# A change to a kernel

A Trainium2 kernel in raw Bass. Each change is traced through the code before it is run; then its result is given, and at the end why.

## The inputs

From the reference program:

~~~python
D_MODEL = 1024
BATCH = 1
SEQ = 128
DEPTH = 2
DEC_BATCH = 1
DEC_SEQ = 128
PAST_LEN = 128
GRID_W = 64
D_RWKV = 512
RWKV_HEAD = 64
N_RWKV_HEADS = D_RWKV // RWKV_HEAD
LORA_W = 64
LORA_A = 64
LORA_G = 128
RWKV_COLS = (D_RWKV, D_RWKV, D_RWKV, LORA_W, LORA_W, LORA_A, LORA_A, LORA_G)
D_RWKV_PROJ = 3 * D_RWKV + 2 * LORA_W + 2 * LORA_A + LORA_G
DECAY_SCALE = math.exp(-0.5)
GN_EPS = 64e-5
D_HYENA = 512
HYENA_ORDER = 2
HYENA_EMB = 33
HYENA_BANDS = (HYENA_EMB - 1) // 2
HYENA_HIDDEN = 64
HYENA_SHORT = 3
HYENA_FAST_DECAY = 0.3
HYENA_SLOW_DECAY = 1.5
HYENA_TARGET = 1e-2
D_HYENA_PROJ = (HYENA_ORDER + 1) * D_HYENA
N_BRANCH = 2
D_IN_PROJ = D_RWKV_PROJ + D_HYENA_PROJ + N_BRANCH * D_MODEL
D_FF = 2816
N_EXPERTS = 8
TOP_K = 2
D_FF_EXPERT = 1408
N_DENSE = (DEPTH + 1) // 2
N_MOE = DEPTH // 2
N_MOD = 6
DEEPNORM_ALPHA = (2 * DEPTH) ** 0.25
DEEPNORM_BETA = (8 * DEPTH) ** -0.25
LN_EPS = 1e-5
POS_BASE = 10000.0
N_KEYS = 48
~~~

The reference program's inputs, by name, type and shape:

~~~text
x_prompt: float32 [1, 128, 1024]
x_sample: float32 [1, 128, 1024]
c: float32 [1, 1024]
state_wkv: float32 [1, 2, 2, 8, 64, 64]
c_ctx: float32 [1024]
w_ada: float32 [2, 1024, 6144]
b_ada: float32 [2, 6144]
w_in: float32 [2, 1024, 5504]
rwkv_mu: float32 [2, 2, 1920]
rwkv_w0: float32 [2, 2, 512]
rwkv_w2: float32 [2, 2, 64, 512]
rwkv_a0: float32 [2, 2, 512]
rwkv_a2: float32 [2, 2, 64, 512]
rwkv_g2: float32 [2, 128, 512]
rwkv_k_k: float32 [2, 512]
rwkv_k_a: float32 [2, 512]
rwkv_r_k: float32 [2, 8, 64]
rwkv_gn_w: float32 [2, 512]
rwkv_gn_b: float32 [2, 512]
hy_conv_w: float32 [2, 3, 1536]
hy_conv_b: float32 [2, 1536]
hy_f1: float32 [2, 33, 64]
hy_fb1: float32 [2, 64]
hy_f2: float32 [2, 64, 64]
hy_fb2: float32 [2, 64]
hy_f3: float32 [2, 64, 2048]
hy_skip: float32 [2, 2, 512]
w_pa: float32 [2, 512, 1024]
w_pb: float32 [2, 512, 1024]
w_o: float32 [2, 1024, 1024]
ln_g: float32 [2, 2, 1024]
ln_b: float32 [2, 2, 1024]
ffn_w_in: float32 [1, 1024, 5632]
ffn_w_out: float32 [1, 2816, 1024]
router_w: float32 [1, 1024, 8]
router_b: float32 [1, 8]
exp_w_in: float32 [1, 8, 1024, 2816]
exp_w_out: float32 [1, 8, 1408, 1024]
~~~

## The kernel

This version passes the check below. Parts that the changes do not touch are left out, as marked.

~~~python
import math
from contextlib import ExitStack
import numpy as np
import concourse.bass as bass
from concourse import mybir
F32 = mybir.dt.float32
F32R = mybir.dt.float32r
I32 = mybir.dt.int32
U8 = mybir.dt.uint8
ALU = mybir.AluOpType
ACT = mybir.ActivationFunctionType
AX = mybir.AxisListType
# ... lines 13 to 15 left out
T = 128
G = 2
TOK = G * T
LAYERS = 2
DR = 512
NH, HD = 8, 64
RB = 15
HB = 12
GB = 16
D_IN = (RB + HB + GB) * P
DECAY_SCALE = math.exp(-0.5)
GN_EPS = 64e-5
LN_EPS = 1e-5
ALPHA = (2 * LAYERS) ** 0.25
D_FF = 2816
FF_E = 1408
NE = 8
WIDE = 3
SMALL = NE - WIDE
ORDER = [0, 1, 3, 4, 5, 6, 7, 2]
CHUNKS = [512, 512, 384]
EMB, HID = 33, 64
RING = 3
ADA = 6 * D // 256
ADA_HEAD = 2 * D // 256
EARLY = ADA_HEAD - 2
ADA_GROUPS = [(0, 0, ADA_HEAD), (0, ADA_HEAD, ADA), (1, 0, ADA_HEAD), (1, ADA_HEAD, ADA)]
TILE = 2048
LEVELS = 7
FIRST_LEVEL, REFINE = 4, 4 + LEVELS
NREF = 2
OUTPUT = REFINE + 1 + 2 * NREF
STEPS = OUTPUT + 2
# ... lines 49 to 54 stand in the diff
ROW_AT, NROW = {}, 0
for _name, _n in ROWS:
    ROW_AT[_name] = NROW
    NROW += _n
def shape_constants():
    i = np.arange(P)
    s, t = i[:, None], i[None, :]
    j = np.arange(T + 1)[None, :]
    tri = np.stack([(s < j) * 1.0 - (s < T // 2), (s >= j) * 1.0 - (s >= T // 2)], 1)
    ang = 2 * np.pi * (s * t % 256) / 256
    nyq = (-1.0) ** i
    cos_a, sin_a = np.cos(ang), np.sin(ang)
    cos_b, sin_b = cos_a.copy(), -sin_a
    cos_b[:, 0] = nyq
    sin_b = sin_b.copy()
    sin_b[:, 0] = nyq
    inv_c, inv_s = 2 * cos_a / 256, -2 * sin_a / 256
    inv_c[0, :] = 1 / 256
    inv_s[0, :] = nyq / 256
    dft = np.stack([cos_a, cos_b, sin_a, sin_b, inv_c, inv_s], 1)
    masks = np.zeros((P, 2, 4, P))
    for d, (strict, incl) in enumerate((((s < t), (s <= t)), ((s > t), (s >= t)))):
        for m, w in enumerate((strict, incl, strict, incl)):
            masks[:, d, m] = w
    level = np.zeros((P, 2, LEVELS, P))
    for lv in range(LEVELS):
        h = 1 << lv
        same = s // (2 * h) == t // (2 * h)
        level[:, 0, lv] = same & ((s // h) % 2 == 0) & ((t // h) % 2 == 1)
        level[:, 1, lv] = same & ((s // h) % 2 == 1) & ((t // h) % 2 == 0)
    lin = np.linspace(0.0, 1.0, T, dtype=np.float32)
    f = np.linspace(1e-4, 15, 16, dtype=np.float32)
    a = np.float32(2 * math.pi / T) * np.arange(T, dtype=np.float32)[:, None] * f
# ... lines 88 to 95 left out
    head = (s // HD == t // HD) * 1.0
    f4 = lambda x: np.ascontiguousarray(x, dtype=np.float32)
    return {"c_ident": f4(np.eye(P)), "c_tri": f4(tri), "c_dft": f4(dft), "c_masks": masks.astype(np.uint8), "c_level": level.astype(np.uint8),
            "c_feats": f4(feats.T), "c_window": f4(np.stack([window, window_b], 1)), "c_pos": f4(pos),
            "c_head": f4(np.stack([head, head / HD], 1)),
            "c_rank": f4(np.broadcast_to(NE - np.arange(NE), (P, NE))),
            "c_moe": f4(np.concatenate([s < t, np.broadcast_to(t + 1.0, (P, P)), np.broadcast_to(np.arange(NE), (P, NE)),
                                        np.ones((P, NE))], 1))}
def group_of(l, j):
    return next(g for g, (m, first, end) in enumerate(ADA_GROUPS) if m == l and first <= j < end)
def group_tiles(g):
    l, first, end = ADA_GROUPS[g]
    return [(l, j) for j in range(first, end)]
def wide(e):
    return e < WIDE
def place(e):
    return ORDER.index(e)
def schedule():
    sched = [("cond",)]
    for j in range(ADA_HEAD):
        sched.append(("ada", 0, j))
        sched += {0: [("bias",)], EARLY - 1: [("consts",), ("params", 0), ("first_turn",), ("row", 0, 0)],
                  EARLY: [("row", 0, 1)]}.get(j, [])
    sched += [("line", 0), ("turn", 0), ("col", 0), ("barrier",)]
    def norm(l, w, turned):
        items = [("gates", l, w), ("resid", l, w, 0), ("z", l, w, 0), ("resid", l, w, 1), ("z", l, w, 1)]
        if turned:
            items += [("ht", *turned, 0), ("ht", *turned, 1), ("ht_done", *turned)]
        return items + [("affine", l, w)]
    sched += [("ht", 0, 0, 0), ("ht", 0, 0, 1), ("ht_done", 0, 0)]
    for l in range(LAYERS):
        sched += [("in", l, i) for i in range(3)] + [("sine", l, 0), ("in", l, 3), ("sine", l, 1), ("in", l, 4), ("keys", l)]
        sched += [("in", l, 5), ("key_norms", l), ("in", l, 6), ("kk_scale", l)]
# ... lines 129 to 139 stand in the diff
            for m, j in [behind.pop(0) for _ in range(gaps[i - 8])]:
# ... lines 141 to 147 stand in the diff
            if piece[0] == "part":
                return piece[3] == 0 and item[0] == "split"
            g = group_of(piece[1], piece[2])
            return item[0] in ("line", "turn", "col") and item[1] < g
        for clock in range(HALF * 9):
            for b in range(8):
                if clock - b * HALF not in CLOCK_OF:
                    continue
                sched.append(("scan", l, b, CLOCK_OF.index(clock - b * HALF)))
                slot += 1
                given += room[CLOCK_OF.index(clock - b * HALF)]
                sched += [item for due, item in pending if due <= slot]
                pending = [(due, item) for due, item in pending if due > slot]
                while given * len(fill) // slots > used:
                    piece, after = fill[used]
                    early = [item for due, item in pending if needed(piece, item)]
                    sched += early
                    pending = [entry for entry in pending if entry[1] not in early]
                    sched.append(piece)
# ... lines 167 to 175 stand in the diff
        if l % 2 == 0:
            sched += [("pair", l, i, 0) for i in range(11)] + [("down", l, 0)]
        else:
            sched += [("router", l)]
            for q, e in enumerate(ORDER):
                before = ORDER[q - 1] if q else 0
                after = ORDER[q + 1] if q + 1 < NE else 0
                if wide(e):
                    for i in range(6):
                        sched.append(("pair", l, i, e))
                        if q == 0:
                            sched.append(("prep", l, i))
                        elif i == 0 and not wide(before):
                            sched.append(("scatter", before))
                    for i in range(6):
                        sched.append(("xdown", l, i, e))
                        if i in (2, 4) and not wide(after):
                            sched.append(("gather", after, i // 2 - 1))
                    continue
                extra = {m: [] for m in range(18)}
                extra[1] += [("silu", e, 0)] + ([] if wide(before) else [("scatter", before)])
                extra[3].append(("hid", e, 0))
                extra[5].append(("silu", e, 1))
                extra[7].append(("hid", e, 1))
                extra[9] += [("silu", e, 2), ("turnh", e, 0)]
                extra[10].append(("turnh", e, 1))
                extra[11].append(("hid", e, 2))
                extra[12].append(("turnh", e, 2))
                if not wide(after):
                    extra[14].append(("gather", after, 0))
                    extra[16].append(("gather", after, 1))
                extra[17].append(("scaled", e))
                for m in range(18):
                    sched += [("stile", l, m, e)] + extra[m]
        sched += norm(l, 1, (l + 1, 0) if l + 1 < LAYERS else None)
    sched.append(("barrier",))
    tiles = []
    for what, *a in sched:
        if what in ("in", "ada") or what == "part" and a[2] == 0:
            tiles.append(("ada" if what == "ada" else "in", a[0], a[1], 0))
        elif what == "conv" and a[1] == 0:
            tiles.append(("in", a[0], 21, 0))
# ... lines 218 to 225 left out
        elif what == "xdown":
            tiles.append(("down", *a))
        elif what == "stile":
            l, m, e = a
            tiles.append((("sg", "su")[m // 2 % 2], l, m // 4 * 2 + m % 2, e) if m < 12 else ("sd", l, m - 12, e))
    return sched, tiles
# ... lines 232 to 237 left out
class Steps:
# ... lines 239 to 243 left out
    def wait_for(self, other, value):
        self.also.append((other, value))
# ... lines 246 to 251 left out
def build(nc, A, y_prompt, y_sample, new_state):
    ctx = ExitStack()
    with ctx:
# ... lines 255 to 327 left out
        LANE, LANES = 6400, 11776 + 2 * (FILL_TO - 14) * TOK
# ... lines 329 to 413 left out
        sched, tiles = schedule()
        NT = len(tiles)
        number = {t: n for n, t in enumerate(tiles)}
# ... lines 417 to 422 left out
        for t in tiles:
            split_no.append(k)
# ... lines 425 to 429 left out
        def split(n):
            return not opening(tiles[n])
        def tile_width(n):
            kind, l, i, e = tiles[n]
            if kind == "in" and i == 7:
                return (KB, P)
            if kind == "ada" or kind == "in":
                return (KB, 256)
            if kind in ("gate", "up"):
                return (KB, 256 if l % 2 == 0 or i < 5 else P)
            if kind in ("pa", "pb"):
                return (4, 512)
            if kind in ("sg", "su"):
                return (4, CHUNKS[i // 2])
            if kind in ("down", "sd") and l % 2 == 1 and i == 5:
                return (1, D)
            return (2, D)
        def half_view(tensor, slot, n, half):
            kind, l, i, e = tiles[n]
            k, w = tile_width(n)
            if kind in ("sg", "su"):
                return tensor[:, slot, half * 1024:half * 1024 + 1024].rearrange("p (k w) -> p k w", k=2)[:, :, 0:w]
            if kind == "sd":
# ... lines 453 to 461 left out
        def tile_source(n, expert=None):
            kind, l, i, e = tiles[n]
            k, w = tile_width(n)
            if kind == "ada":
                src = A["w_ada"][l, :, i * 256:(i + 1) * 256]
            elif kind == "in":
                b = in_blocks(i)[0]
                src = A["w_in"][l, :, b * P:b * P + w]
            elif kind in ("pa", "pb"):
                src = A["w_" + kind][l, :, i * 512:(i + 1) * 512]
            elif kind == "o":
                src = A["w_o"][l, i * 256:(i + 1) * 256, :]
            elif kind in ("gate", "up"):
                half = D_FF if l % 2 == 0 else FF_E
                c = (kind == "up") * half + i * 256
                src = (A["ffn_w_in"][l // 2] if l % 2 == 0 else A["exp_w_in"][l // 2, expert])[:, c:c + w]
            elif kind in ("sg", "su"):
                c = (kind == "su") * FF_E + i // 2 * 512
                src = A["exp_w_in"][l // 2, expert][i % 2 * 512:i % 2 * 512 + 512, c:c + w]
            else:
                src = (A["ffn_w_out"][l // 2] if l % 2 == 0 else A["exp_w_out"][l // 2, expert])[i * 256:i * 256 + k * P, :]
            if kind == "sd" and k == 1:
                return src.rearrange("p (k w) -> p k w", k=2)
            return src.rearrange("(k p) w -> p k w", p=P)
        def in_scan(kind, i):
            return kind == "in" and 8 <= i < FILL_TO
        reader = []
        for kind, l, i, e in tiles:
            ends = kind == "ada" and i + 1 == ADA_GROUPS[group_of(l, i)][2]
            reader.append({"ada": "dve" if ends else None, "in": "act" if i >= 14 else "dve", "gate": "act", "up": "dve"}.get(kind))
        read_no = [sum(r == reader[n] for r in reader[:n + 1]) for n in range(NT)]
        bank_of, last_in_bank = [None] * NT, [None] * NT
        u, held = 0, {}
        for n, (kind, l, i, e) in enumerate(tiles):
# ... lines 496 to 504 stand in the diff
                u += 1
            if reader[n]:
                held[bank_of[n]] = n
        def group_end(g):
            l, first, end = ADA_GROUPS[g]
            return number["ada", l, end - 1, 0]
        pairs = [t[1:] for t in tiles if t[0] == "gate"]
        pair_no = {t: u for u, t in enumerate(pairs)}
        def act_reads_through(l):
            return read_no[max(n for n, t in enumerate(tiles) if t[0] == "gate" and t[1] == l)]
        def dve_reads_through(l):
            return read_no[max(n for n, t in enumerate(tiles) if t[0] == "up" and t[1] == l)]
        def behind_norm(i):
            l, w = divmod(i, 2)
            return number[("o", l, 3, 0) if w == 0 else ("down", l, 10 if l % 2 == 0 else 5, 0 if l % 2 == 0 else ORDER[-1])] + 2
        def moe(n):
            return tiles[n][0] in ("sg", "su", "sd") or tiles[n][0] in ("gate", "up", "down") and tiles[n][1] % 2 == 1
        moe_first = next(n for n in range(NT) if moe(n))
        small_tiles = [n for n in range(NT) if tiles[n][0] in ("sg", "su", "sd")]
        small_no = {n: q for q, n in enumerate(small_tiles)}
        def small_tile(e, m):
            return small_tiles[18 * (e - WIDE) + m]
        def slot_before(n):
            return next(q for q in range(n - 1, -1, -1) if split(q) and split_no[q] == split_no[n] - 2)
        def slot_free(engine, n, half):
            old = slot_before(n)
            if old in small_no and half == 0:
                engine.wait_ge(ev("half_done"), small_no[old] + 1)
            else:
                engine.wait_ge(tile_done, old + 1)
        flat = lambda x: x.rearrange("p a t -> p (a t)")
        act_read = sem("act_read")
        dve_read = sem("dve_read")
        barriers, seen = {}, 0
        for at_, item in enumerate(sched):
            barriers[at_] = seen
            seen += item[0] == "barrier"
        first_of = {}
        for at_, item in enumerate(sched):
            first_of.setdefault(item, at_)
        def barrier_after(item):
            return barriers[first_of[item]] + 1
# ... lines 547 to 549 left out
        def ev(name):
            if name not in E:
                E[name] = sem(name)
            return E[name]
# ... lines 554 to 569 left out
        def _(sp):
            for q, n in enumerate(order):
                if q >= RING:
                    old = order[q - RING]
                    if split(old):
# ... lines 575 to 671 left out
        def _(pe):
            mm = pe.matmul
            def ready(n):
                if split(n):
# ... lines 676 to 679 left out
            def bank_free(n):
                old = last_in_bank[n]
                if old is not None:
                    pe.wait_ge(act_read if reader[old] == "act" else dve_read, read_no[old])
            def product(n, hi, lo, part=0, parts=1):
                kind, l, i, e = tiles[n]
# ... lines 686 to 691 left out
                for b, kb in work[len(work) * part // parts:len(work) * (part + 1) // parts]:
                    out = PS[:, bank_of[n], b * TOK:(b + 1) * TOK]
# ... lines 694 to 715 left out
            def ada(l, j):
# ... lines 717 to 723 left out
                for kb in range(KB):
                    strip = slice(32 * (kb % 4), 32 * (kb % 4) + 32)
                    last = mm(PS[strip, bank_of[n], 0:256], CONDP[:, kb, at_:at_ + 32], w[:, kb, :],
                              start=j == first and kb < 4, stop=j + 1 == end and kb >= 4, skip_group_check=True)
                last.then_inc(tile_done, 1)
            def turn(g):
# ... lines 730 to 733 left out
                for b in range(2):
                    last = mm(PS[:, bank_of[n], 256 + 32 * b:288 + 32 * b], ADAR[:, b * P:(b + 1) * P], SEL[:, :],
# ... lines 736 to 902 left out
            def gn(l, part):
# ... lines 904 to 910 left out
                    pe.wait_ge(ev("gn_dve"), 6 * l + 1)
                    pe.wait_ge(ev("gn_act"), 5 * l + 1)
                    head_rows(TMP, 1, 2).then_inc(ev("gn_ps"), 1)
                elif part == 2:
                    pe.wait_ge(ev("gn_act"), 5 * l + 4)
                    head_sums(TMP3, 0, 6).then_inc(ev("gn_ps"), 1)
                else:
                    pe.wait_ge(ev("gn_dve"), 6 * l + 4)
                    head_spread(2).then_inc(ev("gn_ps"), 1)
            def sine(l, part):
                if part == 0:
                    mm(PS[0:HID, 6, 0:T], F1[:, :], FEATS[:, :], start=True, stop=True).then_inc(ev("filter_ps"), 1)
                else:
                    pe.wait_ge(ev("sines_done"), 2 * l + 1)
                    mm(PS[0:HID, 7, 0:T], F2[:, :], HD1[:, :], start=True, stop=True).then_inc(ev("filter_ps"), 1)
            def filt(l, part):
                if part in (0, 1):
                    if part == 0:
                        pe.wait_ge(f3_in, 32 * (l + 1))
                        pe.wait_ge(ev("sines_done"), 2 * l + 2)
                    else:
                        pe.wait_ge(ev("gn_dve"), 6 * l + 6)
                    for q in range(2):
                        last = mm(PS[:, (4 if part == 0 else 2) + q, :], HD2[:, :], F3[:, 2 * part + q, :], start=True, stop=True)
                    last.then_inc(ev("filter_ps"), 1)
                else:
                    o = part - 2
                    first, third = ((4, 6), (2, 7))[o]
                    pe.wait_ge(ev("filter_dve"), 4 * l + o + 3)
                    if o == 0:
                        pe.wait_ge(ev("gn_dve"), 6 * l + 5)
                    mm(PS[:, first, :], DFT[:, 0, :], HS[:, 2 * o, :], start=True, stop=True)
                    mm(PS[:, first + 1, :], DFT[:, 1, :], HS[:, 2 * o, :], start=True, stop=True)
# ... lines 944 to 949 stand in the diff
                    if o:
                        pe.wait_ge(ev("gated"), 2 * l + g + 1)
                    own = bank_of[number["in", l, 21, 0]]
                    bank = own if o and g else 1 - own
                    if g and not o:
                        pe.wait_ge(ev("zT"), 4 * l + 1)
                    elif g:
                        pe.wait_ge(act_read, read_no[number["in", l, 21, 0]])
                    for b in range(4):
                        last = pe.transpose(PS[:, bank, b * P:(b + 1) * P], HY[:, b, g * T:(g + 1) * T], IDENT[:, :])
                    last.then_inc(ev("zT_ps"), 1)
            def conv(l, o):
                i = l * 2 + o
                if o:
                    turn_z(l, o)
                else:
                    pe.wait_ge(ev("kf"), 4 * l + 4)
                for g in range(G):
                    pe.wait_ge(ev("zT"), 2 * i + g + 1)
                    mm(PS[:, 4 + 2 * g, :], DFT[:, 0, :], ZT[:, g, :], start=True, stop=True)
                    mm(PS[:, 5 + 2 * g, :], DFT[:, 3, :], ZT[:, g, :], start=True, stop=True).then_inc(ev("zF"), 1)
                if o == 0:
                    product(number["in", l, 21, 0], HTH, HTL, 0, 2)
                for g in range(G):
                    pe.wait_ge(ev("spectrum"), 2 * i + g + 1)
                    for b in range(4):
                        out, c = PS[:, 2 + g, b * P:(b + 1) * P], slice(b * P, (b + 1) * P)
                        mm(out, PAB[:, g, 0, c], DFT[:, 4, :], start=True, stop=False)
                        mm(out, CT1[:, g, c], DFT[:, 4, :], start=False, stop=False)
                        mm(out, PAB[:, g, 1, c], DFT[:, 5, :], start=False, stop=False)
                        last = mm(out, CT2[:, g, c], DFT[:, 5, :], start=False, stop=True)
                    last.then_inc(ev("conv_ps"), 1)
                if o == 0:
                    product(number["in", l, 21, 0], HTH, HTL, 1, 2)
            def merge(l, i):
# ... lines 985 to 987 left out
                for x, (kind, hi, lo) in enumerate((("pa", YAH, YAL), ("pb", YBH, YBL))):
                    n = number[kind, l, i, 0]
# ... lines 990 to 1094 left out
            def gather(e, part):
# ... lines 1096 to 1099 left out
                elif j == 0:
                    before = ORDER[place(e) - 1]
                    pe.wait_ge(act_read, read_no[number["gate", LAYERS - 1, 5, before]])
                    pe.wait_ge(dve_read, read_no[number["up", LAYERS - 1, 5, before]])
# ... lines 1104 to 1115 left out
            def stile(l, m, e):
                n, j = small_tile(e, m), e - WIDE
                kind, _, i, _ = tiles[n]
# ... lines 1119 to 1132 left out
                for half in range(2):
# ... lines 1134 to 1136 left out
                    for x in range(2 if k > 1 else 1):
                        if kind == "sd":
# ... lines 1139 to 1143 left out
                        else:
                            kb = 4 * (i % 2) + 2 * half + x
                            first, end = kb == 0, kb == KB - 1
                            hi, lo, out = XGH[:, kb, :], XGL[:, kb, :], PS[:, (0, 2, 0)[i // 2] + (kind == "su"), 0:w]
# ... lines 1148 to 1171 left out
            for item in sched:
                what, a = item[0], item[1:]
                if what == "barrier":
                    k_bar += 1
                    pe.wait_ge(act_stage, k_bar)
                    pe.wait_ge(dve_stage, k_bar)
                elif what == "in":
                    product(number["in", a[0], a[1], 0], HTH, HTL)
                elif what == "pair":
                    l, i, e = a
                    if l % 2 == 1 and i == 0 and place(e) and not wide(ORDER[place(e) - 1]):
                        j = ORDER[place(e) - 1] - WIDE
                        pe.wait_ge(ev("turned_lo"), 3 * j + 3)
                        pe.wait_ge(ev("hidden_small"), 3 * j + 3)
                    product(number["gate", l, i, e], HTH, HTL)
                    product(number["up", l, i, e], HTH, HTL)
                elif what == "down":
                    l, e = a
                    acc[0] = acc[1] = 0
                    for i in range(11):
                        pe.wait_ge(ev("pair_lo"), pair_no[l, i, e] + 1)
                        accumulate(number["down", l, i, e], AH, AL, acc, 22)
                    pe.wait_ge(act_read, act_reads_through(l))
                    pe.wait_ge(dve_read, dve_reads_through(l))
                    gate_rows(l, 1)
                elif what == "xdown":
                    l, i, e = a
                    if i == 0:
                        acc[0] = 0 if e == ORDER[0] else acc[0]
                        acc[1] = 11 * (place(e) % 2)
                        if e == ORDER[0]:
                            pe.wait_ge(ev("route_act"), 4)
                    pe.wait_ge(ev("pair_lo"), pair_no[l, i, e] + 1)
                    accumulate(number["down", l, i, e], AH, AL, acc, 11 * WIDE)
                    if i == 5 and e == ORDER[-1]:
                        pe.wait_ge(act_read, act_reads_through(l))
# ... lines 1208 to 1215 stand in the diff
                else:
                    {"cond": cond, "bias": bias, "consts": consts, "params": params, "ada": ada, "key_norms": key_norms, "kk_scale": kk_scale, "turn": turn, "ht": ht, "wprep": wprep, "scan": scan,
                     "gn": gn, "sine": sine, "ht_done": ht_done, "filter": filt, "turn_z": turn_first, "first_turn": first_turn, "conv": conv, "merge": merge, "o": out_proj, "router": router,
                     "prep": prep, "gather": gather, "stile": stile, "turnh": turnh, "scatter": scatter}[what](*a)
        @block.scalar
        def _(act):
            steps = Steps(act, sem("act_steps"))
            fn = act.activation
            def make_hi(n):
                if n >= NT or not split(n):
                    return
                m = split_no[n]
                act.wait_ge(ring_in[ring_no[n] % RING], 16 * (ring_no[n] // RING + 1))
                for half in range(2):
                    if m >= 2:
                        slot_free(act, n, half)
                    fn(half_view(WH, m % 2, n, half), half_view(WRING, ring_no[n] % RING, n, half), ACT.Copy).then_inc(hi_ready, 2)
            def split_tile(l, i, q):
                n = number["in", l, i, 0]
                m = split_no[n]
                if q == 0:
                    act.wait_ge(ring_in[ring_no[n] % RING], 16 * (ring_no[n] // RING + 1))
                    prev = next(o for o in range(n - 1, -1, -1) if split(o) and split_no[o] == m - 2)
                    act.wait_ge(tile_done, prev + 1)
                c = slice(q * TILE // 4, (q + 1) * TILE // 4)
                fn(WH[:, m % 2, c], WRING[:, ring_no[n] % RING, c], ACT.Copy).then_inc(hi_ready, 1)
            def cond():
                act.dma_start(COND[0:8, :], A["c_ctx"].rearrange("(k p) -> k p", p=P)).then_inc(cond_in, 16)
                act.dma_start(COND[8:16, :], A["c"][0].rearrange("(k p) -> k p", p=P)).then_inc(cond_in, 16)
                act.dma_start(IDENT[:, :], A["c_ident"]).then_inc(cond_in, 16)
                act.dma_start(BROW[:, :, :], A["b_ada"].rearrange("l (b p) -> b l p", p=P)).then_inc(bias_in, 16)
                for q, name in enumerate(("ln_g", "ln_b")):
                    for w in range(2):
                        act.dma_start(LNR[(2 * q + w) * KB:(2 * q + w + 1) * KB, :, :],
                                      A[name][:, w, :].rearrange("l (b p) -> b l p", p=P)).then_inc(bias_in, 16)
                act.dma_start(X[:, 0, :], A["x_prompt"][0]).then_inc(x_in, 16)
                act.dma_start(X[:, 1, :], A["x_sample"][0]).then_inc(x_in, 16)
                act.wait_ge(ev("start_ps"), 1)
                act.wait_ge(ev("pool_set"), 1)
                fn(CONDP[:, :, 30:32], PS[:, 2, 0:16].rearrange("p (g k) -> p k g", g=G), ACT.Silu).then_inc(ev("cond_silu"), 1)
            def row(l, j):
                make_hi(number["in", l, j, 0])
            def line(g):
                n = group_end(g)
                act.wait_ge(tile_done, n + 1)
                if g:
                    act.wait_ge(ev("ada_turn"), g)
                fn(ADAR[:, :], PS[:, bank_of[n], 0:256], ACT.Copy).then_inc(ev("ada_row"), 1)
            def mod_columns(l, w):
                return 3 * w * 8, (3 * w + 1) * 8
            def ht(l, w, g):
                shift, scale = mod_columns(l, w)
                act.wait_ge(ev("xT"), (2 * l + w) * 4 + 2 * g + 1)
                t = slice(g * T, (g + 1) * T)
                for kb in range(4):
                    steps(fn(HTF[:, kb, t], PS[:, 2 + 2 * g, kb * P:(kb + 1) * P], ACT.Identity,
                             bias=MODT[:, l, shift + kb, g:g + 1], scale=MODT[:, l, scale + kb, g:g + 1]))
                steps.wait()
                fn(HTH[:, 0:4, t], HTF[:, 0:4, t], ACT.Copy).then_inc(ev("ht_hi"), 1)
                steps.wait_for(ev("ht_hi"), 2 * (2 * l + w) + g + 1)
                if l == 1 and w == 1 and g == 1:
                    fn(RWH[:, :, :], RW_[:, :, :], ACT.Copy).then_inc(ev("router_hi"), 1)
            def ht_done(l, w):
                if l + w and not moe(behind_norm(2 * l + w - 1)):
                    make_hi(behind_norm(2 * l + w - 1))
                steps.wait()
            def mixed(l, i):
                make_hi(number["in", l, i, 0] + 2)
                mix(l, i)
            def mix(l, i):
                n = number["in", l, i, 0]
                act.wait_ge(tile_done, n + 1)
                for x, b in enumerate(in_blocks(i)):
                    src = PS[:, bank_of[n], x * TOK:(x + 1) * TOK]
                    if b < RB:
                        last = fn(RW[:, b, :], src, ACT.Identity, scale=CEN[:, b:b + 1])
                    elif b < RB + HB:
                        c = b - RB
                        last = fn(HY[:, c, :], src, ACT.Identity, scale=PT[:, ROW_AT["cw1"] + c:ROW_AT["cw1"] + c + 1],
                                  bias=PT[:, ROW_AT["cb"] + c:ROW_AT["cb"] + c + 1])
                    else:
                        last = fn(SG[:, b - RB - HB, :], src, ACT.Sigmoid)
                if i < 14:
                    last.then_inc(ev("center"), 1)
                    steps.wait_for(ev("center"), l * 14 + i + 1)
                else:
                    last.then_inc(act_read, 1)
                    steps.wait_for(act_read, read_no[n])
            def key_norms(l):
                act.wait_ge(ev("kk_dve"), 4 * l + 2)
                fn(NRM[:, :], NRM[:, :], ACT.Sqrt).then_inc(ev("kk_root"), 1)
                steps.wait_for(ev("kk_root"), l + 1)
            def wprep(l):
                act.wait_ge(ev("wprep_dve"), 2 * l + 1)
                fn(WLOW, WLOW, ACT.Tanh).then_inc(ev("wprep_act"), 1)
                for x in range(4):
                    act.wait_ge(ev("wprep_ps"), l * 7 + x + 1)
                    fn(SGW[:, x, :], PS[:, 2 + x, :], ACT.Sigmoid).then_inc(ev("wprep_act"), 1)
                for g in range(G):
                    act.wait_ge(ev("wprep_ps"), l * 7 + 5 + g)
                    steps(fn(VT[:, g, :], PS[:, 6 + g, :], ACT.Copy))
                act.wait_ge(ev("wprep_dve"), 2 * l + 2)
                steps(fn(GLOW, GLOW, ACT.Sigmoid))
# ... lines 1319 to 1355 left out
            def gn(l, part):
# ... lines 1357 to 1390 left out
            def copy_z(l, o):
                for g in range(G):
                    act.wait_ge(ev("zT_ps"), 2 * (2 * l + o) + g + 1)
                    own = bank_of[number["in", l, 21, 0]]
                    bank = own if o and g else 1 - own
                    fn(ZT[:, g, :], PS[:, bank, :], ACT.Copy).then_inc(ev("zT"), 1)
            def conv(l, o):
                if o == 0:
                    make_hi(number["in", l, 21, 0] + 2)
                    mix(l, 21)
# ... lines 1401 to 1408 left out
            def merge(l, i):
                make_hi(number["pa", l, i, 0] + 2)
                make_hi(number["pb", l, i, 0] + 2)
# ... lines 1412 to 1414 left out
            def gates(l, w):
                if w == 0:
                    for j in range(3 if l % 2 == 0 else 2):
                        make_hi(number["o", l, j, 0] + 2)
# ... lines 1419 to 1427 left out
            def router(l):
# ... lines 1429 to 1435 left out
                make_hi(moe_first)
                make_hi(moe_first + 1)
# ... lines 1438 to 1449 left out
            def stile(l, m, e):
                make_hi(small_tile(e, m) + 2)
# ... lines 1452 to 1477 left out
            def pair(l, i, e):
                n = number["gate", l, i, e]
                make_hi(n + 2)
# ... lines 1481 to 1485 left out
                fn(SL[:, u % 2, 0:w // P, :], PS[:, bank_of[n], 0:w * 2].rearrange("p (b t) -> p b t", t=TOK), ACT.Silu)\
                    .then_inc(act_read, 1)
                make_hi(n + 3)
# ... lines 1489 to 1495 left out
            def down(l, e):
                for i in range(11):
                    if number["down", l, i, e] + 2 != behind_norm(2 * l + 1):
                        make_hi(number["down", l, i, e] + 2)
            def xdown(l, i, e):
                make_hi(number["down", l, i, e] + 2)
            k_bar = 0
            for item in sched:
                what, a = item[0], item[1:]
                if what == "barrier":
# ... lines 1506 to 1511 left out
                elif what in ("in", "later"):
# ... lines 1513 to 1515 left out
                else:
                    {"cond": cond, "row": row, "line": line, "mix": mix, "split": split_tile, "ht": ht, "ht_done": ht_done, "key_norms": key_norms, "wprep": wprep,
                     "scan": scan, "gn": gn, "sine": sine, "filter": filt, "turn_z": first_turn, "conv": conv, "merge": merge,
# ... lines 1519 to 1521 left out
        def _(dve):
# ... lines 1523 to 1526 left out
            def make_lo(n):
                if n >= NT or not split(n):
                    return
                m = split_no[n]
                for half in range(2):
                    dve.wait_ge(hi_ready, 4 * m + 2 * half + 2)
                    tt(half_view(WL, m % 2, n, half), half_view(WRING, ring_no[n] % RING, n, half),
                       half_view(WH, m % 2, n, half).bitcast(F32), ALU.subtract).then_inc(lo_ready, 2)
# ... lines 1535 to 1571 left out
            def col(g):
                n = group_end(g)
                l, first, end = ADA_GROUPS[g]
                dve.wait_ge(ev("ada_turn"), g + 1)
                if g == 0:
                    steps.wait()
                k_ = end - first
                for b in range(2):
                    bias = BADT[:, l, 2 * first:2 * end].rearrange("p (t b a) -> p b t a", b=2, a=1)[:, b].broadcast_to([P, k_, 2])
                    out = MODT[:, l, 2 * first:2 * end, :].rearrange("p (t b) c -> p b t c", b=2)[:, b]
                    turned = PS[:, bank_of[n], 256 + 32 * b:256 + 32 * b + 2 * k_].rearrange("p (t c) -> p t c", c=2)
                    last = tt(out, turned, bias, ALU.add)
                    if b == 0:
                        steps(last)
                last.then_inc(dve_read, 1)
                steps.wait_for(dve_read, read_no[n])
            def ht(l, w, g):
                shift, scale = 3 * w * KB, (3 * w + 1) * KB
                dve.wait_ge(ev("xT"), (2 * l + w) * 4 + 2 * g + 2)
                t = slice(g * T, (g + 1) * T)
                for kb in range(4, 8):
                    steps(ts(HTF[:, kb, t], PS[:, 3 + 2 * g, (kb - 4) * P:(kb - 3) * P], MODT[:, l, scale + kb, g:g + 1],
                             MODT[:, l, shift + kb, g:g + 1], ALU.mult, ALU.add))
                steps.wait()
                steps(dve.tensor_copy(HTH[:, 4:8, t], HTF[:, 4:8, t]))
                steps.wait()
                dve.wait_ge(ev("ht_hi"), 2 * (2 * l + w) + g + 1)
                tt(HTL[:, :, t], HTF[:, :, t], HTH[:, :, t].bitcast(F32), ALU.subtract).then_inc(ev("ht_lo"), 1)
                steps.wait_for(ev("ht_lo"), 2 * (2 * l + w) + g + 1)
                if l == 1 and w == 1 and g == 1:
                    dve.wait_ge(ev("router_hi"), 1)
                    tt(RWL[:, :, :], RW_[:, :, :], RWH[:, :, :].bitcast(F32), ALU.subtract).then_inc(ev("router_lo"), 1)
            def ht_done(l, w):
                if l + w and not moe(behind_norm(2 * l + w - 1)):
                    make_lo(behind_norm(2 * l + w - 1))
                steps.wait()
            def mixed(l, i):
                make_lo(number["in", l, i, 0] + 2)
                mix(l, i)
            def mix(l, i):
                n = number["in", l, i, 0]
                if i >= 14:
                    return
                dve.wait_ge(ev("center"), l * 14 + i + 1)
                blocks = list(enumerate(in_blocks(i)))
                for side in range(2):
                    for x, b in blocks:
                        src = PS[:, bank_of[n], x * TOK:(x + 1) * TOK].rearrange("p (g t) -> p g t", g=G)
                        dst = RW[:, b, :] if b < RB else HY[:, b - RB, :]
                        dst = dst.rearrange("p (g t) -> p g t", g=G)
                        o, s = (dst[:, :, 1:T], src[:, :, 0:T - 1]) if side == 0 else (dst[:, :, 0:T - 1], src[:, :, 1:T])
                        c = b + side * (RB + HB)
                        last = stt(o, s, PT[:, c:c + 1], o, ALU.mult, ALU.add)
                        if side == 1 and (x, b) == blocks[-1]:
                            last.then_inc(dve_read, 1)
                            steps.wait_for(dve_read, read_no[n])
                        else:
                            steps(last)
                    if side == 0:
                        steps.wait()
            def keys(l):
                steps.wait()
                for b in range(4):
                    steps(ts(KK[:, b, :], RW[:, 4 + b, :], param("kk", b), None, ALU.mult))
                steps.wait()
                tt(TMP[:, :, :], KK[:, :, :], KK[:, :, :], ALU.mult).then_inc(ev("kk_dve"), 1)
            def key_norms(l):
                dve.wait_ge(ev("kk_norm"), 2 * l + 1)
                ts(NRM[:, :], PS[:, 2, 0:TOK], 1e-24, None, ALU.max).then_inc(ev("kk_dve"), 1)
                dve.wait_ge(ev("kk_root"), l + 1)
                dve.reciprocal(NRM[:, :], NRM[:, :]).then_inc(ev("kk_dve"), 1)
                steps.wait_for(ev("kk_dve"), 4 * l + 3)
            def kk_scale(l):
# ... lines 1645 to 1739 left out
            def gn(l, part):
# ... lines 1741 to 1801 left out
            def conv(l, o):
# ... lines 1803 to 1822 left out
                if o == 0:
                    make_lo(number["in", l, 21, 0] + 2)
# ... lines 1825 to 1834 left out
            def merge(l, i):
                make_lo(number["pa", l, i, 0] + 2)
                make_lo(number["pb", l, i, 0] + 2)
                dve.wait_ge(tile_done, number["pb", l, i, 0] + 1)
                dve.wait_ge(act_read, read_no[number["in", l, 21, 0]])
# ... lines 1840 to 1850 left out
            def gates(l, w):
                if w == 0:
                    for j in range(3 if l % 2 == 0 else 2):
                        make_lo(number["o", l, j, 0] + 2)
# ... lines 1855 to 1898 left out
            def router(l):
# ... lines 1900 to 1974 left out
                make_lo(moe_first)
                make_lo(moe_first + 1)
# ... lines 1977 to 2002 left out
            def stile(l, m, e):
                make_lo(small_tile(e, m) + 2)
# ... lines 2005 to 2021 left out
            def pair(l, i, e):
                n = number["gate", l, i, e]
                make_lo(n + 2)
# ... lines 2025 to 2027 left out
                dve.wait_ge(act_read, read_no[n])
# ... lines 2029 to 2033 left out
                tt(SL[:, u % 2, 0:nb, :], SL[:, u % 2, 0:nb, :],
                   PS[:, bank_of[n + 1], 0:w * 2].rearrange("p (b t) -> p b t", t=TOK), ALU.mult).then_inc(ev("hidden"), 1)
                dve.wait_ge(ev("hidden"), u + 1)
                dve.sem_inc(dve_read, 1)
                make_lo(n + 3)
# ... lines 2039 to 2042 left out
            def down(l, e):
                for i in range(11):
                    if number["down", l, i, e] + 2 != behind_norm(2 * l + 1):
                        make_lo(number["down", l, i, e] + 2)
            def xdown(l, i, e):
                make_lo(number["down", l, i, e] + 2)
            k_bar = 0
            for item in sched:
                what, a = item[0], item[1:]
                if what == "barrier":
# ... lines 2053 to 2056 left out
                elif what in ("in", "later"):
                    mixed(*a)
                elif what == "row":
                    make_lo(number["in", a[0], a[1], 0])
                elif what in ("first_turn", "cond", "o", "turn_z", "part", "ada", "turn", "z", "line", "silu", "scatter"):
                    pass
                else:
                    {"mix": mix, "split": split_tile, "bias": bias, "consts": consts, "params": params, "col": col, "keys": keys, "key_norms": key_norms, "kk_scale": kk_scale, "gating": gating,
                     "values": values, "ht": ht, "ht_done": ht_done, "wprep": wprep, "scan": scan,
                     "gn": gn, "sine": sine, "filter": filt, "conv": conv, "merge": merge, "gates": gates,
# ... lines 2067 to 2069 left out
def kernel(**inputs):
# ... lines 2071 to 2074 left out
    for name, value in [*inputs.items(), *shape_constants().items()]:
        a = np.ascontiguousarray(value)
        arrays[f"in_{name}"] = a
        aps[name] = nc.dram_tensor(f"in_{name}", a.shape, mybir.dt.from_np(a.dtype), kind="ExternalInput").ap()
    outs = [nc.dram_tensor(f"out_{i}", shape, F32, kind="ExternalOutput").ap()
# ... lines 2080 to 2083 left out
~~~

## The check

Each version is built for the chip and then run in the instruction-level simulator with its race detector on. The run must end, and the outputs must be finite and agree with the reference within bounds. A version can fail by a data race, a semaphore race, a deadlock, NaN or inf, wrong values, a read of memory that it has not written, or a refusal by the build. The simulator fills memory that was never written with NaN and refuses most reads of bytes that still belong to an earlier tile.

## Change 1, to the kernel above

~~~diff
--- before.py
+++ after.py
@@ -49,6 +49,7 @@
 CLOCK_OF = list(range(STEPS))
 HALF = (CLOCK_OF[-1] + 1) // 2
 FILL_TO = 19
+HELD_TO = 21
 ROOM = {0: 4, 1: 2, 2: 2}
 ROWS = [("mu0", RB), ("cw0", HB), ("mu1", RB), ("cw2", HB), ("cw1", HB), ("cb", HB), ("a0", 8), ("kk", 4), ("ka", 4),
         ("rk", 4), ("gw", 4), ("gb", 4), ("sk", 8), ("w0", 8)]
@@ -129,11 +130,12 @@
         sched += [("values", l), ("in", l, 7), ("wprep", l), ("barrier",)]
         fill, pieces = [], 8
         behind = [(m, j) for g in ((1, 2), (3,))[l] for m, j in group_tiles(g)]
-        gaps = ([2] * 10 + [4], [2, 1, 2, 1, 2, 1, 2, 1, 2, 1, 1])[l]
-        for i in range(8, FILL_TO):
+        gaps = ([2] * 10 + [4, 0, 0], [2, 1, 2, 1, 2, 1, 2, 1, 2, 1, 1, 0, 0])[l]
+        for i in range(8, HELD_TO):
             after = {p: [] for p in range(pieces)}
-            after[7].append((1, ("mix", l, i)))
-            if i + 1 < FILL_TO:
+            if i < FILL_TO:
+                after[7].append((1, ("mix", l, i)))
+            if i + 1 < HELD_TO:
                 for q in range(4):
                     after[4 + q].append((1, ("split", l, i + 1, q)))
             fill += [(("part", l, i, p, pieces), after[p]) for p in range(pieces)]
@@ -141,7 +143,6 @@
                 g = group_of(m, j)
                 ends = [(1, ("line", g)), (4, ("turn", g)), (7, ("col", g))] if j + 1 == ADA_GROUPS[g][2] else []
                 fill.append((("ada", m, j), ends))
-        fill[-1][1].extend((2 + q, ("split", l, FILL_TO + q // 4, q % 4)) for q in range(8))
         room = [ROOM.get(step, 1) for step in range(STEPS)]
         slots, slot, used, pending, given = 8 * sum(room), 0, 0, [], 0
         def needed(piece, item):
@@ -167,9 +168,8 @@
                     pending = sorted(pending + [(slot + delay, item) for delay, item in after], key=lambda entry: entry[0])
                     used += 1
         sched += [item for due, item in pending]
-        rest = [[("part", l, i, 0, 1), ("later", l, i)] for i in range(FILL_TO, 22)]
-        sched += [("barrier",), ("gn", l, 0), ("filter", l, 0), ("turn_z", l), ("gn", l, 1)] + rest[0]
-        sched += [("gn", l, 2), ("filter", l, 2), ("gn", l, 3), ("filter", l, 1)] + rest[1] + [("filter", l, 3)]
+        sched += [("barrier",), ("gn", l, 0), ("filter", l, 0), ("gn", l, 1), ("later", l, 19), ("gn", l, 2), ("filter", l, 2)]
+        sched += [("gn", l, 3), ("later", l, 20), ("turn_z", l), ("filter", l, 1), ("filter", l, 3)]
         sched += [("conv", l, 0), ("gating", l), ("conv", l, 1)]
         sched += [("merge", l, 0), ("merge", l, 1), ("o", l)] + norm(l, 0, (l, 1))
         sched += [("params", l + 1)] if l + 1 < LAYERS else []
@@ -496,9 +496,9 @@
             if kind == "ada":
                 bank_of[n] = 1
                 last_in_bank[n] = held.get(1) if i == ADA_GROUPS[group_of(l, i)][1] else None
-            elif in_scan(kind, i):
-                bank_of[n] = 0
-                last_in_bank[n] = held.get(0)
+            elif kind == "in" and 8 <= i < HELD_TO:
+                bank_of[n] = int(i == HELD_TO - 1)
+                last_in_bank[n] = held.get(bank_of[n])
             elif reader[n]:
                 bank_of[n] = u % 2
                 last_in_bank[n] = held.get(u % 2)
@@ -944,6 +944,7 @@
                     mm(PS[:, third, :], DFT[:, 2, :], HS[:, 2 * o + 1, :], start=True, stop=True)\
                         .then_inc(ev("filter_ps"), 1)
             def turn_first(l):
+                pe.wait_ge(act_read, read_no[number["in", l, 20, 0]])
                 turn_z(l, 0)
             def turn_z(l, o):
                 for g in range(G):
@@ -1208,8 +1209,6 @@
                         pe.wait_ge(dve_read, dve_reads_through(l))
                         gate_rows(l, 1)
                 elif what == "part":
-                    if a[1] == 20:
-                        pe.wait_ge(ev("zT"), 4 * a[0] + 2)
                     product(number["in", a[0], a[1], 0], HTH, HTL, a[2], a[3])
                 elif what in ("gates", "resid", "z", "affine", "later", "row", "line", "mix", "split", "col", "keys", "values", "silu", "hid", "scaled", "gating"):
                     pass
~~~

### Trace

1. Hunks, in order.
 - `HELD_TO = 21` is added; `FILL_TO` stays 19, so `LANES` is unchanged.
 - `gaps` grows to 13 entries, the fill loop runs i = 8..20, `mix` stays limited to i < 19, and splits reach tile 20.
 - The trailing `fill[-1]` extension, which split 19 and 20, goes.
 - After the scan the order becomes gn0, filter0, gn1, later19, gn2, filter2, gn3, later20, turn_z, filter1, filter3. The `part` items of 19 and 20 leave that stretch.
 - Banks: tiles 8..19 take bank 0, tile 20 takes bank 1, and `u` no longer counts 19 and 20.
 - `turn_first` gains a wait on `act_read`.
 - The `zT` wait before part 20 goes.

2. Counts. ADA = 24 and ADA_HEAD = 8. Layer 0 has 16 + 8 = 24 tiles behind, and gaps give 2*10+4 = 24. Layer 1 has 16, and 2+1+...+1 = 16. Indices 11 and 12 hold 0, so `gaps[i - 8]` is in range at i = 20 and `behind` is exactly empty. Tile order stays ..., last ada, 19, 20, 21, as before, so `read_no`, `split_no` and ring numbering are unchanged.

3. Are splits of 19 and 20 still complete and single? `after[4 + q]` at i = 18 emits the four quarters of 19, at i = 19 those of 20, and i = 20 emits none. The last quarter may still be pending at piece 0 of the next tile, but `piece[3] == 0 and item[0] == "split"` pulls it ahead. Split 20 uses slot m%2, shared with 18, and ACT waits `act.wait_ge(tile_done, prev + 1)` for 18, whose eight parts precede 19 on PE. After that, `later` 19 calls `make_hi(n + 2)`, which is tile 21, waiting on 19; `later` 20 makes pa0, waiting on 20. Both are complete in the scan, and the `hi_ready` order is 19, 20, 21, pa0 as before.

4. Bank 1 in the scan: can part 20 overwrite an ada group still being turned? `last_in_bank` for 20 is `held.get(1)`, the last group end, whose reader is dve, and `bank_free` waits on `dve_read`. Its body is printed; its call site inside `product` is left out. If `col` came later than part 20 in the schedule, PE could also block ahead of `turn`, so the slots need running.
 STEPS = 18, HALF = 9, sum(room) = 23, slots = 184. Layer 0 has 104 + 24 = 128 pieces. The last ada is index 111, issued at given = 161, slot 122; line, turn and col fall due at 123, 126 and 129. Part 20 piece 0 is index 120, issued at given = 174, slot 134. Layer 1 has 120 pieces: index 103 goes at given 160, slot 121, col due 128; index 112 goes at given 174, slot 134. Turn and col precede part 20 in both layers.

5. Denser filling: could a tile's `mix` land behind the next tile's piece 0? `needed` does not force `mix`, and `mix` is due one slot later. If part i piece 7 and part i+1 piece 0 fell in one slot, PE would wait in `bank_free` for a read queued on ACT or DVE behind the next scan step, a possible cycle.
 Layer 0 has gaps of at least 2 through tile 18, so four pieces in one slot would be needed; the largest burst is 4*128/184 = 2.8, at most 3. Layer 1 has gaps of 1, so three suffice. There pieces are floor(given*15/23), and step 0 of block b jumps given from 15+23k to 19+23k, issuing 9+15k to 11+15k: 9-11, 24-26, 39-41, 54-56, 69-71, 84-86, 99-101. The dangerous triples start at 17, 36, 55, 74, 93, 102. None coincides: at 54-56 tile 13's piece 7 is 55, and tile 14's piece 0 is 57, in a later slot, where `due <= slot` emits the mix first. A slot with room 2 issues at most two pieces. Between 19 and 20 the gap is 0, but the banks differ.

6. Bank parity after the change. Two increments of `u` vanish per layer, so parity holds elsewhere. Layer 0: in 0..7 bring u to 8, tile 21 gets bank 0, u = 9. Eleven gate/up pairs bring 31, in 0..7 of layer 1 bring 39, and tile 21 gets bank 1.

7. The moved transpose. `turn_z(l, 0)` writes bank `1 - own`: bank 1 in layer 0 (tile 20 there), bank 0 in layer 1 (tile 19 there). Is the held product read first? `pe.wait_ge(act_read, read_no[number["in", l, 20, 0]])` needs ACT's read of 20, which follows its read of 19 in ACT's strict FIFO with completion increments; 18, 19, 20 are counted in order. Both banks are covered. For g = 1, `zT` 4l+1 guards the reuse. Tile 21 then takes bank 0 after 19 or bank 1 after 20, with held entries naming those reads. At o = 1, g = 1 writes `own` after the read of 21. The Trainium skill's PSUM page makes two engines in one bank and quadrant a collision; these waits keep PE and ACT apart.

8. The removed `zT` wait protected bank `1 - own` from part 20 after the transpose. Part 20 now precedes the transpose, so the hazard runs the other way and step 7 covers it.

9. Deadlock after the barrier? ACT reaches later20 after gn3, needing only `tile_done`, already given in the scan, and weight tiles. PE reaches turn_z after gn3. ACT's `copy_z` follows later20, and PE supplies `zT_ps` before filter1. DVE passes `turn_z`, and its later20 needs only `hi_ready`. PE and ACT agree on the order of filter1, filter3 and conv. No cycle appears.

10. Do gn or filter write banks 0 and 1 while 19 and 20 are held? Printed filter parts use 2 to 7; printed gn calls name 2, 6 and 2. gn part 0 is left out, so its bank is not seen. SG blocks for 19 and 20 are still written only after the barrier, so the lane area sized by `FILL_TO` is respected; later20 now precedes filter1, and overlays there are not printed.

11. Weighing. No printed line yields a failure. The riskiest new access is the first transpose into a bank holding tile 19 or 20, closed by the new `act_read` wait; next is part 20 in bank 1, closed by col at slot 129 or 128 ahead of 134. What remains is the hidden gn part and overlays. The forecast is that the version passes.

Verdict before the run: it passes the check (chance of passing: 77 in 100).

### Result

The version deadlocked.

~~~text
DeadlockException: Deadlock detected!
simulate(): machine quiescent with 8 timeline(s) still parked — deadlock:
  Core 0: ACT waits for SP, SP waits for PE, PE waits for DVE, DVE waits for ACT.
  Core 0: ACT is stuck at I-13655 (EventSemaphore, just before kernel.py:1240): ring_in0 (Sem100) is 272 and must be >= 288. SP I-307 (DMACopy, kernel.py:582) would add 16, but SP is stuck at it; 77 more instructions would add to it.
  Core 0: SP is stuck at I-307 (DMACopy, kernel.py:582): tile_done (Sem103) is 48 and must be >= 49. PE I-3983 (Matmult, kernel.py:726) would add 1, but comes 17 instructions after I-3963, where PE is stuck; 236 more instructions would add to it.
  Core 0: PE is stuck at I-3963 (EventSemaphore, just before kernel.py:853): crossed0 (Sem162) is 27 and must be >= 28. DVE I-16404 (TensorTensor, kernel.py:1664) would add 1, but comes 2 instructions after I-16401, where DVE is stuck; 28 more instructions would add to it.
  Core 0: DVE is stuck at I-16401 (TensorTensor, kernel.py:1539): hi_ready (Sem104) is 76 and must be >= 77. ACT I-13656 (Activation, kernel.py:1240) would add 1, but comes 1 instruction after I-13655, where ACT is stuck; 463 more instructions would add to it.
  Core 0: PL is stuck at I-1562 (TensorScalarPtr, kernel.py:626): rate1 (Sem132) is 3 and must be >= 4. ACT I-13661 (Activation, kernel.py:1332) would add 1, but comes 4 instructions after I-13655, where ACT is stuck; 4 more instructions would add to it.
~~~

## Trying a fix

ACT, SP, PE and DVE wait on each other in layer 0. Its `in` tile 19 is number 51: 16 tiles, ten groups of three, then tile 18 as 46 and four ada tiles 47 to 50. Its split number is 19, so the first quarter gives `hi_ready` 4 * 19 + 1 = 77. Its ring wait is 16 * (51 // 3 + 1) = 288 on `ring_in0`. SP's load reuses the slot of tile 48, an ada tile, and needs `tile_done` 49. The change hangs tile 19's splits on parts 4 to 7 of tile 18, ahead of that ada tile on PE, and PE meets a scan step that needs DVE first. The raised `HELD_TO` beside the gap of 4 sets this off. The splits can follow tile 48; moving ada tiles behind tile 19 would, by itself, put part 20's bank 1 wait before `turn`.

~~~diff
--- before.py
+++ after.py
@@ -136,5 +136,5 @@
             if i < FILL_TO:
                 after[7].append((1, ("mix", l, i)))
-            if i + 1 < HELD_TO:
+            if i + 1 < HELD_TO and gaps[i - 8] < RING:
                 for q in range(4):
                     after[4 + q].append((1, ("split", l, i + 1, q)))
@@ -144,4 +144,6 @@
                 ends = [(1, ("line", g)), (4, ("turn", g)), (7, ("col", g))] if j + 1 == ADA_GROUPS[g][2] else []
                 fill.append((("ada", m, j), ends))
+            if gaps[i - 8] >= RING:
+                fill[-RING][1].extend((1 + q, ("split", l, i + 1, q)) for q in range(4))
         room = [ROOM.get(step, 1) for step in range(STEPS)]
         slots, slot, used, pending, given = 8 * sum(room), 0, 0, [], 0
~~~

With a gap of 4, `fill[-RING]` is the second ada tile, number 48, so its product precedes every split of tile 19 on PE, and SP can load tile 51. `needed` still pulls leftover quarters ahead of part 19. Other gaps are at most 2 and keep their splits; piece counts and slots stay the same. The new risk is small, as ACT and DVE take the quarters closer together. The larger one is what the deadlock hid: the left-out overlays that `later` 20 may meet before filter 1. Chance of passing: 77 in 100.

The patched version passed the check.

The run bears out the cause and the forecast: with tile 19's splits behind the second ada tile, the ring of waits is gone, and the overlays left out brought no failure in the simulator; the patched version was not run on a chip. The splits themselves run on ACT and DVE, not on PE; what counts is that tile 48's product stands ahead of them in the schedule, so that no scan step queued behind a split stands before it on PE. It cures the fault, keeps the change whole and leaves the other tiles' splits as they were. It gives up the earlier start of tile 19's splits, beside tile 18's last parts. The printed gaps show no other place to mend.

## Why change 1 failed

A load into the ring waits until the tile `RING` places earlier has been released, so a split must not be queued ahead of anything that the work releasing that tile still needs. Queuing it behind that work, as the patch does, is one way to make sure of this. The rule comes from the code and the message. Before the change, `fill[-1][1].extend(...)` queued these splits behind the last ada tile. On a chip the waits are equally unsatisfiable; the Trainium skill's hang page lists such waits as a cause of hangs.

The trace in hindsight. Step 3 went wrong. It asked whether the splits were complete and closed on `act.wait_ge(tile_done, prev + 1)`, which guards the WH slot, not the load into the ring. The wait above it in `split_tile`, `act.wait_ge(ring_in[ring_no[n] % RING], ...)`, was not traced. Its "Both are complete in the scan" is therefore false for tile 19 in layer 0. SP's wait on `tile_done`, PE's wait on `crossed0` and DVE's wait on `hi_ready` for a split stand in left-out lines; the message supplies those three links of the cycle.

Step 2 had the gap of 4, and the code has `RING = 3`. Setting its `2*10+4` beside the new split times would have shown the conflict. Step 2's unchanged ring numbering is right, but it says nothing of when a slot is released, and the splits had moved earlier.

Step 9 looked for cycles only after the barrier, and step 5 only through `bank_free`. Step 9's "already given in the scan" is false in layer 0, where the scan never ends, and so is step 11's "No printed line yields a failure": `RING`, `gaps` and `split_tile` are printed. The slot arithmetic of step 4 recounts correctly, and the patched version keeps those slots.

To carry over. When a change moves the use of a prefetched tile earlier in in-order queues, count the tiles between it and the one whose ring slot it takes, and check that nothing the release of this older tile still needs, on any engine, stands behind the moved wait.
